# A change to a kernel

A Trainium2 kernel in Tile. Each change is traced through the code before it is run; then its result is given, and at the end why.

## The inputs

From the reference program:

~~~python
D_MODEL = 1024
BATCH = 1
SEQ = 1024
DEPTH = 1
GRID_W = 64
CTX_LEN = 256
MLSTM_HEADS = 4
MLSTM_DH = 128
MLSTM_W = MLSTM_HEADS * MLSTM_DH
MLSTM_CHUNK = 64
QK_CONV = 3
N_GATES = 4 * MLSTM_HEADS
ATTN_HEADS = 8
KV_HEADS = 2
ATTN_DH = 64
ATTN_W = ATTN_HEADS * ATTN_DH
KV_W = KV_HEADS * ATTN_DH
GQA_GROUP = ATTN_HEADS // KV_HEADS
WINDOW = 128
ATTN_BLOCK = 128
ROPE_BASE = 10000.0
ROPE_AXIS_PAIRS = ATTN_DH // 4
MIX_W = MLSTM_W + ATTN_W
IN_SPLITS = (2 * MLSTM_W, 3 * MLSTM_W, 4 * MLSTM_W, 4 * MLSTM_W + N_GATES,
             4 * MLSTM_W + N_GATES + ATTN_W, 4 * MLSTM_W + N_GATES + ATTN_W + KV_W)
IN_COLS = 4 * MLSTM_W + N_GATES + ATTN_W + 2 * KV_W
D_FF = 2816
FFN_CONV = 3
EPS = 1e-6
POOL_WINDOWS = (2, 4, 8, 16)
POOL_GROUP = D_MODEL // 8
POOL_WIDTH = len(POOL_WINDOWS) * POOL_GROUP
DIL_PAIRS = ((128, 1), (512, 4), (2048, 16))
DIL_HEADS_PER_GROUP = 4
DIL_HEADS = len(DIL_PAIRS) * DIL_HEADS_PER_GROUP
DIL_HEAD_DIM = 64
REL_BUCKETS = 32
def setup_inputs(seed=0):
    out = dict(first_inputs(seed))
    for name, value in second_inputs(seed + 1).items():
        if name != "x":
            out[name + "_2"] = value
    return out
def setup_inputs(seed=0):
    import zlib
    import numpy as np
    out = dict(_drawn_inputs(seed))
    spreads = {}
    factors = {'ctx': 2.746,
     'norm_mix': 8.0,
     'norm_ffn': 7.132,
     'qk_conv_b': 64.0,
     'mlstm_norm': 8.0,
     'attn_sink': 8.0,
     'ffn_conv_b': 8.0,
     'attn_norm_g_2': 4.157,
     'pool_scale_2': 6.547,
     's5_a_re_2': 64.0,
     's5_a_im_2': 28.352,
     's5_log_dt_2': 30.144,
     's5_b_re_2': 40.448,
     's5_b_im_2': 39.688,
     's5_c_re_2': 40.776,
     's5_c_im_2': 39.776,
     'ffn_norm_g_2': 13.094,
     'final_norm_g_2': 8.019,
     'rel_bias_2': 3.092}
    for name, (base, spread) in spreads.items():
        noise = np.random.default_rng([zlib.crc32(name.encode()), seed]).standard_normal(out[name].shape)
        drawn = base * np.exp(spread * noise) if base else spread * noise
        out[name] = jnp.asarray(drawn.astype(out[name].dtype))
    for name, factor in factors.items():
        out[name] = (out[name] * factor).astype(out[name].dtype)
    return out
~~~

## The kernel

This version passes the check below. Parts that the changes do not touch are left out, as marked.

~~~python
# ... lines 1 to 5 stand in the diff
from concourse import mybir
F32 = mybir.dt.float32
F32R = mybir.dt.float32r
BF16 = mybir.dt.bfloat16
AF = mybir.ActivationFunctionType
ALU = mybir.AluOpType
AX = mybir.AxisListType
PSUM = bass.MemoryType.PSUM
DRAM = bass.MemoryType.DRAM
P = 128
D = 1024
T = 1024
HT = 512
KC = D // P
SLOT = 8 * 129
# ... lines 21 to 25 left out
NF = 22
DOWN = (4, 4, 4, 4, 2, 4)
# ... lines 28 to 40 left out
def const_f32():
    parts = []
    idx = np.arange(P)
    ident = np.eye(P)
    parts.append(("ident", ident))
    parts.append(("nident", -ident))
    parts.append(("rev", ident[::-1]))
    parts.append(("triu", (idx[:, None] <= idx[None, :]) * 1.0))
    parts.append(("tril", (idx[:, None] >= idx[None, :]) * 1.0))
# ... lines 50 to 53 left out
    parts.append(("wmask", np.concatenate([z, z, prev, z, nxt], 1)))
    p = np.arange(P)
    d_, i_, h_ = p // 64, (p % 64) // 4, p % 4
    parts.append(("sel8", (d_ * 4 + h_)[:, None] == np.arange(8)[None, :]))
    parts.append(("oh16", i_[:, None] == np.arange(16)[None, :]))
    selt = np.zeros((P, P))
    selt[:8] = ((d_ * 4 + h_)[:, None] == np.arange(8)[None, :]).T
    parts.append(("sel8t", selt))
    parts.append(("mfwd", np.where(q > c, NEG, 0.0)))
    parts.append(("mbwd", np.where(q < c, NEG, 0.0)))
    off = 0
    arrs = []
    for n, a in parts:
# ... lines 67 to 86 left out
def dil_tables():
    oh = np.zeros((3, 32, 384), np.float32)
    neg = np.full((3, 4, 384), NEG, np.float32)
    for g, unit in enumerate((1, 4, 16)):
# ... lines 91 to 113 left out
def layout(i):
    A = {}
# ... lines 116 to 118 left out
    A["c"] = np.ascontiguousarray(i["c"].reshape(1, D))
    A["c_ctx"] = np.ascontiguousarray(i["c_ctx"].reshape(1, D))
    A["w_ada"] = np.ascontiguousarray(i["w_ada"][0].T.reshape(48, P, D))
    A["b_ada"] = cols(i["b_ada"][0])
    w_in = i["w_in"][0]
    W = 512
    o = 0
    qm, km, vm, om = (w_in[:, j * W : (j + 1) * W] for j in range(4))
    o = 4 * W
# ... lines 128 to 135 left out
    qa = qa.reshape(D, 8, 64)[:, perm].reshape(D, 512)
# ... lines 137 to 166 left out
    w2 = i["w_in_2"][0]
# ... lines 168 to 222 left out
class Kern:
    def __init__(self, ctx, tc, A, OUT, dbg):
        self.ctx, self.tc, self.nc, self.A, self.OUT, self.dbg = ctx, tc, tc.nc, A, OUT, dbg
# ... lines 226 to 228 left out
        self.wp = pool("wp", 2)
        self.s4 = pool("s4", 31)
        self.sm = pool("sm", 3)
        self.mm = pool("mm", 1, space=PSUM)
        self.turn = 0
        self.ax = pool("ax", 4, space=PSUM)
        self.dp = pool("dp", 1, space=DRAM)
    def nm(self, s):
        self.n += 1
        return f"{s}_{self.n}"
    def big(self, name="t", dt=F32):
        return self.slot(name, dt)[:, 0:T]
    def slot(self, name="t", dt=F32):
        return self.s4.tile([P, SLOT], dt, tag="s4", name=self.nm(name))
    def small(self, w, name="c", bufs=None):
        return self.sm.tile([P, w], F32, tag=f"sm{w}", name=self.nm(name), bufs=bufs or 4)
    def pmm(self, turn=None):
        i, self.turn = (self.turn, 1 - self.turn) if turn is None else (turn, self.turn)
        return self.mm.tile([P, T], F32, tag=f"mm{i}", name=self.nm("mm"))
# ... lines 248 to 255 left out
    def fill(self, fp, bufs=1, turn=None, raw=False):
# ... lines 257 to 264 left out
        self.gd, self.raw, self.todo = {}, set(), [(b, m) for b in range(4) for m in range(KC)]
        nc, cp, A = self.nc, self.cp, self.A
# ... lines 267 to 292 left out
    def split_w(self, w, to=None):
        n = w.shape[-1]
        if to is not None:
            hi, lo = to[:, 0:n], to[:, HT : HT + n]
            self.split(w, hi, lo)
            return [[t[:, c : c + P] for c in range(0, n, P)] for t in (hi, lo)]
        hi = self.wp.tile([P, HT], F32R, tag="wh", name=self.nm("wh"), bufs=4)[:, :n]
        lo = self.wp.tile([P, HT], F32R, tag="wl", name=self.nm("wl"), bufs=4)[:, :n]
        self.split(w, hi, lo)
        return [[t[:, c : c + P] for c in range(0, n, P)] for t in (hi, lo)]
    def gemm(self, hi, lo, targets, first=True, last=True, k0=0, **kw):
        nc = self.nc
        n = len(targets[0][1])
        for k in range(n):
            wh, wl = hi[k0 + k], lo[k0 + k]
# ... lines 308 to 325 left out
    def split(self, src, hi, lo, scale=None):
        nc = self.nc
        if scale is None:
            first = nc.scalar.activation(hi, src, AF.Copy)
            nc.vector.tensor_tensor(lo, src, hi.bitcast(F32), ALU.subtract)
        else:
            first = nc.scalar.activation(hi, src, AF.Copy, scale=scale)
            nc.vector.scalar_tensor_tensor(lo, src, scale, hi.bitcast(F32), ALU.mult, ALU.subtract)
        return first
# ... lines 335 to 343 left out
        for _ in range(3):
# ... lines 345 to 348 left out
    def sumsq(self, acc, x, first, g=None, eng=None):
# ... lines 350 to 397 left out
    def norm_split(self, x, r, g, s, hi, lo, eng=None, low=None):
# ... lines 399 to 414 left out
        nc, A = self.nc, self.A
# ... lines 416 to 432 left out
    def block1_mix(self):
        nc, tc, A = self.nc, self.tc, self.A
# ... lines 435 to 437 left out
        pp = ex2.enter_context(tc.tile_pool(name="b1p", bufs=1))
# ... lines 439 to 463 left out
        wa = []
# ... lines 465 to 474 left out
        raw = []
# ... lines 476 to 481 left out
        def products(i, k):
            hi, lo = early[i]
            self.gemm(hi, lo, [(pe[i][h], hh2[h][k : k + 1], hl2[h][k : k + 1]) for h in range(2)], first=k == 0, last=k == KC - 1, k0=k)
        with tc.manual_schedule():
# ... lines 486 to 500 left out
            for i in range(3):
                w = self.wp.tile([P, D], F32, tag="w", name=self.nm("w"), bufs=3)
                nc.sync.dma_start(w, A["w_fm1"][8 + i])
                raw.append(w)
# ... lines 505 to 537 left out
        after = ExitStack()
        after.enter_context(tc.issue_after(self.last.ins))
        nc.sync.dma_start(self.const[:, P:], A["const"][:, P:])
        csilc = self.ada_setup(pp, "c_ctx")
        spill = {}
        cos, sin = self.big("cos"), self.big("sin")
        def project(m, ch=None, cl=None):
            hi, lo = self.load_w(A["w_fm1"][m], D)
# ... lines 546 to 585 left out
        qad = self.dp.tile([4, P, T], F32, name="qad")
        for m in (12, 13, 14, 15):
            ps, _ = project(m)
            nc.sync.dma_start(qad[m - 12], rope(ps))
            for i in range(4):
                c = (m - 12) * 2 + i % 2 + 8 * (i // 2)
                w = self.wp.tile([P, D], F32, tag="w", name=self.nm("wa"), bufs=3) if i % 2 else pp.tile([P, D], F32, tag="wtl", name=self.nm("wa"), bufs=4)
                self.ada_cols(c, csilc, self.adaC, w, not i % 2)
        ch, cl = [], []
        cht = [self.big("ch", F32R) for _ in range(2)]
        clt = [self.big("cl", F32R) for _ in range(2)]
# ... lines 597 to 604 left out
        def token_weights(c0, cw, per):
            wth, wtl = [], []
            for k0 in range(0, KC, per):
                nk = min(per, KC - k0)
                w = self.wp.tile([P, nk * cw], F32, tag="w", name=self.nm("wt"), bufs=3)
                nc.sync.dma_start(w.rearrange("p (k c) -> p k c", k=nk), A["w_tm"][k0 : k0 + nk, :, c0 : c0 + cw].rearrange("k p c -> p k c"))
                hi, lo = self.slot("wth", F32R)[:, : nk * cw], pp.tile([P, T], F32R, tag="wtl", name=self.nm("wtl"), bufs=4)[:, : nk * cw]
                self.split(w, hi, lo)
# ... lines 613 to 616 left out
        t = self.big("kcs")[:, :NCTX]
        nc.scalar.activation(t, pc, AF.Copy)
        kcd = self.dp.tile([P, NCTX], F32, name="kcd")
        nc.sync.dma_start(kcd, t)
        tw = token_weights(*groups[0])
        spill[16] = self.spill("ka", rope(ps))
        gb = ep.tile([P, 16], F32, name="gb")
# ... lines 624 to 629 stand in the diff
            nc.vector.memset(t[:, :, :, 128:129], 1.0)
            vx += [t[:, 0], t[:, 1]]
        for g, (c0, cw, per) in enumerate(groups):
            wth, wtl = token_weights(c0, cw, per) if g else tw
            for b in range(10):
                ps = self.pax()
                pa = ps[:, :cw]
                for k in range(KC):
                    if b < 2:
                        a = ch[k][:, b * P : (b + 1) * P], cl[k][:, b * P : (b + 1) * P]
                    else:
                        a = hh[k][:, (b - 2) * P : (b - 1) * P], hl[k][:, (b - 2) * P : (b - 1) * P]
                    nc.tensor.matmul(pa, lhsT=a[0], rhs=wth[k], start=k == 0, stop=False)
                    nc.tensor.matmul(pa, lhsT=a[0], rhs=wtl[k], start=False, stop=False)
# ... lines 644 to 649 stand in the diff
                nc.vector.tensor_copy(v, ps[:, 128:256])
                va.append(v)
                ib = 1 - b if b < 2 else 11 - b
                for d, i in ((0, b), (1, ib)):
                    nc.vector.tensor_tensor(
                        G[:, :, d, i, :],
                        ps[:, 256 + 8 * d : 264 + 8 * d].rearrange("p (g h) -> p g h", g=2),
# ... lines 657 to 662 stand in the diff
        win = self.window(ep, qad, spill[16], kcd, va)
        for m in range(8):
            if m == 6:
                next(lstm)
            if m == 5:
                next(win)
# ... lines 669 to 677 left out
            for _ in range(4):
                c = later.pop(0)
                self.ada_cols(c, csil, self.adaT, self.wp.tile([P, D], F32, tag="w", name=self.nm("wa"), bufs=3))
# ... lines 681 to 687 left out
        ys, first = {}, self.load_w(A["w_out"][0], D)
        for h in range(2):
            for k in order:
# ... lines 691 to 693 left out
                self.split(ym[k][:, sl], ys[k][0][:, sl], ys[k][1][:, sl])
        yh, yl = ([[ys[k][i][:, h * HT : (h + 1) * HT] for k in order] for h in range(2)] for i in range(2))
        ex.close()
        xs = [self.big("x") for _ in range(KC)]
        def out(m, h):
            x = xs[m][:, h * HT : (h + 1) * HT]
            nc.sync.dma_start(x, A["xT"][m * P : (m + 1) * P, h * HT : (h + 1) * HT])
            hi, lo = self.load_w(A["w_out"][m], D) if m or h else first
            ps = self.pmm()[:, 0:HT]
            self.gemm([hi[k] for k in order], [lo[k] for k in order], [(ps, yh[h], yl[h])])
            nc.vector.scalar_tensor_tensor(x, ps, self.adaT[:, 16 + m : 17 + m], x, ALU.mult, ALU.add)
        return self.finish(xs, out, lambda k: (self.adaT[:, 32 + k : 33 + k], self.adaT[:, 24 + k : 25 + k]))
    def finish(self, xs, out, gain):
# ... lines 707 to 709 left out
        xd = [self.dp.tile([P, T], F32, name=self.nm("xf"), tag=self.nm("xf")) for _ in range(KC)]
        def norm(k, sl, eng, row=None):
            x = xs[k][:, sl]
            g, s = gain(k)
            row = r[:, sl] if row is None else row
            if s is None:
# ... lines 716 to 719 left out
        B = {}
        for sl in (L, R):
            for m in range(KC):
                out(m, 0 if sl is L else 1)
# ... lines 724 to 726 left out
                if sl is R:
                    norm(m, L, nc.vector)
                    if m % 4 == 0:
                        B[("B11", "B21")[m // 4]] = hi, lo = self.half_tiles(4, "bh"), self.half_tiles(4, "bl")
                    self.split(xs[m][:, L], hi[m % 4], lo[m % 4])
            row = self.rstd(r[:, sl], acc[:, sl])
        return xd, B, self.factors(xs, B, norm, row)
    def factors(self, xs, B, norm, row):
        nc = self.nc
        L, R = slice(0, HT), slice(HT, T)
        sub = lambda eng, o, x, y: eng.tensor_tensor(o, x, y, ALU.subtract)
        pairs = list(zip(xs[:4], xs[4:]))
        def split(name, k, t):
            if k % 2 == 0:
                pair = [self.half_tiles(2, n) for n in ("bh", "bl")]
                for i in range(2):
                    B.setdefault(name, ([], []))[i].extend(pair[i])
            hi, lo = B[name]
            self.split(t, hi[k], lo[k])
        for k, (x, y) in enumerate(pairs):
# ... lines 747 to 749 left out
            split("T1", k, t)
        yield
        for k, (x, y) in enumerate(pairs):
            norm(k + 4, R, nc.vector)
            sub(nc.vector, x[:, R], y[:, R], x[:, R])
            split("B22", k, y[:, R])
        yield
        for k, (x, y) in enumerate(pairs):
            nc.vector.tensor_tensor(x[:, L], x[:, R], x[:, L], ALU.add)
            split("T2", k, x[:, L])
        yield
        for k, (x, y) in enumerate(pairs):
            sub(nc.vector, y[:, L], y[:, L], x[:, L])
            split("T3", k, x[:, R])
        yield
# ... lines 765 to 783 stand in the diff
        if first is None:
            ps = self.pmm()
            pa, pc = ps[:, 0:HT], ps[:, HT:T]
        else:
            pa, pc = first
# ... lines 789 to 796 stand in the diff
        if pc is None:
            pc = self.pax()
        prod(pc, a12, "B21")
        add(a0, pc, a0)
        yield
# ... lines 802 to 808 stand in the diff
        def p6():
            prod(pa, s2, "T2", first=False, last=False)
# ... lines 811 to 834 stand in the diff
            nc.vector.tensor_tensor(y[:, 0:HT], y[:, 0:HT], v0, ALU.mult)
            nc.vector.tensor_tensor(y[:, HT:T], y[:, HT:T], v1, ALU.mult)
# ... lines 837 to 843 stand in the diff
            for i in g:
                next(i)
        next(steps)
        for i in g:
            next(i)
        cur = run(3)
        for _ in range(6):
            next(cur)
        for j in range(4, NF):
# ... lines 853 to 860 stand in the diff
    def down(self, fp, W, xd, yd, add):
        nc = self.nc
        xs = []
        L, R = slice(0, HT), slice(HT, T)
        big = lambda: fp.tile([P, T], F32, tag="g", name=self.nm("g"), bufs=8)
        def build(j0, pn, B):
            n = pn // 2
            new = self.big if j0 <= DOWN[0] else big
            def put(name, k, t):
                if name not in B:
                    if n == 1:
                        u = self.big("bf", F32R)
                        B[name] = [u[:, L]], [u[:, R]]
                    elif n == 2:
                        B[name] = self.half_tiles(n, "bh"), self.half_tiles(n, "bl")
                    else:
                        us = [self.big("bf", F32R) for _ in range(n)]
                        B[name] = [u[:, L] for u in us], [u[:, R] for u in us]
                hi, lo = B[name]
                self.split(t, hi[k], lo[k])
            ts = []
            for k in range(n):
                x, y = new(), new()
                for sl in (L, R):
                    nc.sync.dma_start(x[:, sl], yd[j0 + k][:, sl])
                nc.sync.dma_start(y, yd[j0 + n + k])
                ts.append((x, y))
            sub = lambda o, x, y: nc.gpsimd.tensor_tensor(o, x, y, ALU.subtract)
            each = list(enumerate(ts))
            for k, (x, y) in each:
                put("B11", k, x[:, L])
            yield
            for k, (x, y) in each:
                t = self.sm.tile([P, HT], F32, tag="it", name=self.nm("t1"), bufs=2)
                sub(t, x[:, R], x[:, L])
                put("T1", k, t)
            yield
            for k, (x, y) in each:
                sub(x[:, R], y[:, R], x[:, R])
                nc.gpsimd.tensor_tensor(x[:, L], x[:, R], x[:, L], ALU.add)
                put("T2", k, x[:, L])
            yield
            for k, (x, y) in each:
                put("B21", k, y[:, L])
            yield
            for k, (x, y) in each:
                put("B22", k, y[:, R])
            yield
            for k, (x, y) in each:
                put("T3", k, x[:, R])
            yield
            for k, (x, y) in each:
                sub(y[:, L], y[:, L], x[:, L])
                put("T4", k, y[:, L])
            yield
        def plain(j0, pn, B):
            for j in range(pn):
                hi, lo = (fp.tile([P, T], F32R, tag="g", name=self.nm("g"), bufs=8) if j0 and j < 3 else self.big("g", F32R) for _ in range(2))
                for tag, sl in (("it", L), ("dt", R)):
                    y = self.sm.tile([P, HT], F32, tag=tag, name=self.nm("y"), bufs=2)
                    nc.sync.dma_start(y, yd[j0 + j][:, sl])
                    self.split(y, hi[:, sl], lo[:, sl])
                for a, b in zip(("hi", "lo"), (hi, lo)):
                    B.setdefault(a, []).append(b)
                yield
        def row(m, j0, pn, B):
            hi, lo = self.load_w(W[m, :, j0 * P : (j0 + pn) * P], pn * P)
            ps = self.pmm()
            self.gemm(hi, lo, self.xtargets(ps, self.halves(B["hi"]), self.halves(B["lo"])))
            add(m, xs[m], ps)
        def pair(m, j0, pn, B):
# ... lines 932 to 934 left out
            def cut(t):
                hi, lo = self.split_w(t)
                n = pn // 2
                return [(hi[i : i + n], lo[i : i + n]) for i in range(0, len(hi), n)]
            def fetch():
                w = self.wp.tile([P, D], F32, tag="w", name=self.nm("w"), bufs=3)
                nc.sync.dma_start(w[:, : 4 * c].rearrange("p (a c) -> p a c", a=2), W[m : m + 5 : 4, :, j0 * P : (j0 + pn) * P].rearrange("a p c -> p a c"))
                v["A1"], v["A2"] = ws = w[:, : 2 * c], w[:, 2 * c : 4 * c]
                v["a11"], v["a12"], v["a21"], v["a22"] = (t[:, i * c : (i + 1) * c] for t in ws for i in range(2))
            def sums():
                t = v["t"] = big()
                v["s1"], v["s2"], v["s3"] = t[:, 0:c], t[:, c : 2 * c], v["a11"]
                comb(v["s1"], v["a21"], v["a22"], ALU.add)
                comb(v["s2"], v["s1"], v["a11"], ALU.subtract)
            def sums2():
                comb(v["s3"], v["a11"], v["a21"], ALU.subtract)
                comb(v["a21"], v["a12"], v["s2"], ALU.subtract)
# ... lines 952 to 957 left out
            def cut4():
                (v["S3"],) = cut(v["s3"])
            def prod(bank, a, b, q, **k):
# ... lines 961 to 967 left out
                self.gemm(*v[a], [(ps,) + tuple(B[b])], skip_group_check=True, **k)
# ... lines 969 to 971 left out
            return list(zip(PREP, (fetch, sums, cut1, cut2, sums2, cut3, cut4))) + [
                (0, lambda: prod("a", "A11", "B11", 0, last=False)),
                (1, lambda: prod("b", "S1", "T1", 3, last=False)),
                (3, lambda: prod("a", "S2", "T2", 1, first=False, last=False)),
                (4, lambda: prod("c", "A12", "B21", 0)),
                (5, lambda: prod("b", "S4", "B22", 1, first=False)),
                (6, lambda: prod("a", "S3", "T3", 3, first=False, last=False)),
                (9, lambda: prod("a", "A22", "T4", 2, first=False)),
            ]
        plan, j0, at = [], 0, 0
        B = {}
        make = lambda i: plain if i in PLAIN or i == len(DOWN) - 1 else build
        first = make(0)(0, DOWN[0], B)
        for i, pn in enumerate(DOWN[:-1]):
            if i in PLAIN:
                for m in range(KC):
                    plan.append((at + pn * m, lambda a=(m, j0, pn, B): row(*a)))
                at += pn * KC
            else:
                for m in range(4):
                    plan += [(at + 7 * m + t, f) for t, f in pair(m, j0, pn, B)]
                at += 28
            j0, B = j0 + pn, {}
            nxt = make(i + 1)
            when = LAST if i + 2 == len(DOWN) else BUILD
            nxt = nxt(j0, DOWN[i + 1], B)
            plan += [(at + t - 0.5, lambda nxt=nxt: next(nxt, None)) for t in when]
        plan.sort(key=lambda p: p[0])
        for _ in first:
# ... lines 1001 to 1004 left out
        for _, f in plan:
# ... lines 1006 to 1020 left out
    def window(self, ep, qd, kd, kcd, va):
        nc, A = self.nc, self.A
# ... lines 1023 to 1025 left out
        for v in range(2):
            raw, hi, lo = self.big("kr"), self.big("kh", F32R), self.big("kl", F32R)
# ... lines 1028 to 1030 left out
        raw, t = self.big("kr"), self.big("kc", F32R)
# ... lines 1032 to 1036 left out
        def queries(n, v):
            raw, t = (self.wp.tile([P, 512], d, tag="wl", name=self.nm("q"), bufs=4) for d in (F32, F32R))
# ... lines 1039 to 1051 left out
        def scores(n, v):
            lo_, hi_ = span(n)
            nk = 2 + hi_ - lo_
            W = nk * P
# ... lines 1056 to 1060 left out
            for j in range(4):
# ... lines 1062 to 1070 left out
                    s = self.mp.tile([P, 640], F32, tag="ws", name=self.nm("ws"), bufs=5)
                sw, pw, mask = s[:, :W], ps[:, :W], self.c("wmask")[:, :W]
                if n == 0:
                    o = CONST_W["wmask"][0]
                    mask = self.const[:, o : o + 768].rearrange("p (a c) -> p a c", a=2)[:, :, 0:256]
                    sw, pw = (t.rearrange("p (a c) -> p a c", a=2) for t in (sw, pw))
# ... lines 1077 to 1095 left out
                t = self.wp.tile([P, 512], F32, tag="wh", name=self.nm("pt"), bufs=4)
# ... lines 1097 to 1144 left out
    def mlstm(self, ep, km, kc, qm, vx, so, G):
# ... lines 1146 to 1217 left out
        for h in range(4):
# ... lines 1219 to 1245 left out
            yield
            st = []
            for d in range(2):
                S = self.slot("st").rearrange("p (n e) -> p n e", n=8)
                prev = None
                for i0 in range(0, 9, 3):
                    pp = self.pax()
                    for i in range(i0, i0 + 3):
                        o = (i - i0) * 129
                        n = blk(d, i)
                        nc.tensor.matmul(pp[:, o : o + 129], lhsT=kw[d][n], rhs=vx[n][:, h, :], start=True, stop=True)
                    for i in range(i0, i0 + 3):
                        o = (i - i0) * 129
                        c = col(d, i, h)
                        if i == 0:
                            dst = self.mp.tile([P, 129], F32, tag="st0", name=self.nm("st0"), bufs=2)
                            nc.vector.tensor_copy(dst, pp[:, o : o + 129])
                        else:
                            dst = S[:, i - 1, :]
                            nc.vector.scalar_tensor_tensor(dst, prev, ast[:, c : c + 1], pp[:, o : o + 129], ALU.mult, ALU.add)
                        prev = dst
                st.append(S)
            yield
# ... lines 1269 to 1272 left out
            for half in range(2):
# ... lines 1274 to 1277 left out
                for d in range(2):
                    pd = self.pax()
                    for j in range(4):
                        c = col(d, blk(d, half * 4 + j + 2), h)
                        for i, part in enumerate((Mh, Ml)):
                            nc.tensor.matmul(
                                pd[:, j * P : (j + 1) * P],
                                lhsT=nid[:, c : c + 1].to_broadcast([P, P]),
                                rhs=part,
# ... lines 1287 to 1290 left out
                    it = self.sm.tile([P, 512], F32, tag="it", name=self.nm("it"), bufs=2)
                    dt = self.sm.tile([P, 512], F32, tag="dt", name=self.nm("dt"), bufs=2)
                    for j in range(4):
                        c = col(d, blk(d, half * 4 + j + 2), h)
                        nc.scalar.activation(it[:, j * P : (j + 1) * P], pd[:, j * P : (j + 1) * P], AF.Exp, bias=m0b[:, c : c + 1])
# ... lines 1296 to 1301 left out
                    nc.vector.tensor_tensor(QI[d][:, sl], qm[h][:, sl], it, ALU.mult)
            yield
# ... lines 1304 to 1330 left out
            yield
# ... lines 1332 to 1350 left out
            yield sg
    def block1_ffn(self, xd, B, steps):
        nc, tc, A = self.nc, self.tc, self.A
        with tc.tile_pool(name="f1", bufs=1) as fp:
            cw = fp.tile([P, 4 * NF], F32, name="fcw")
            nc.sync.dma_start(cw, A["ffn_conv"])
            def hidden(j, a):
                c = lambda i: cw[:, i * NF + j : i * NF + j + 1]
                y = self.big("y")
                nc.scalar.activation(y, a, AF.Identity, scale=c(1), bias=c(3))
                nc.vector.scalar_tensor_tensor(y[:, 1:T], a[:, 0 : T - 1], c(0), y[:, 1:T], ALU.mult, ALU.add)
# ... lines 1362 to 1368 stand in the diff
            kept = {}
            def out(m, h):
                if h == 0 and m < 4:
                    kept[m] = w(m, fp.tile([P, T], F32R, name=self.nm("wk")))
                hi, lo = kept[m] if m < 4 else w(m)
                ps = self.pmm()[:, 0:HT]
                self.gemm(hi, lo, [(ps, gh[h], gl[h])])
                add(m, xs[m][:, h * HT : (h + 1) * HT], ps)
            self.block2_norm(xs, out)
    def block2_norm(self, xs, out):
        nc, A = self.nc, self.A
        gg = self.gg
        self.xh = [self.big("xh", F32R) for _ in range(KC)]
        self.xl = [self.big("xl", F32R) for _ in range(KC)]
        self.xd = [self.dp.tile([P, T], F32, name=self.nm("xd"), tag=f"xd{k}") for k in range(KC)]
# ... lines 1384 to 1388 left out
        self.first = []
        def early(m):
            hi, lo = self.load_w(A["w_sbqk"][m], D)
            ps = self.pax()
            self.gemm(hi, lo, [(ps, self.xh2[0], self.xl2[0])])
            self.first.append((ps, hi, lo))
# ... lines 1395 to 1424 left out
    def tm_weights(self, src, cw, pool=None):
        nc = self.nc
        wh, wl = [], []
        per = T // cw
        for k0 in range(0, KC, per):
            w = self.wp.tile([P, T], F32, tag="w", name=self.nm("wt"), bufs=3)
            nc.sync.dma_start(w.rearrange("p (k c) -> p k c", k=per), src[k0 : k0 + per].rearrange("k p c -> p k c"))
            hi, lo = ((pool or self.s4).tile([P, T] if pool else [P, SLOT], F32R, tag=f"{n}{k0}" if pool else "s4", name=self.nm(n))[:, 0:T] for n in ("wth", "wtl"))
            self.split(w, hi, lo)
            wh += [hi[:, j * cw : (j + 1) * cw] for j in range(per)]
            wl += [lo[:, j * cw : (j + 1) * cw] for j in range(per)]
        return wh, wl
    def tm_gemm(self, ps, tok, wh, wl):
        nc = self.nc
        for k in range(KC):
            a, b = tok(self.xh[k]), tok(self.xl[k])
            nc.tensor.matmul(ps, lhsT=a, rhs=wh[k], start=k == 0, stop=False)
            nc.tensor.matmul(ps, lhsT=a, rhs=wl[k], start=False, stop=False)
            nc.tensor.matmul(ps, lhsT=b, rhs=wh[k], start=False, stop=k == KC - 1)
    def spill(self, name, t):
        d = self.dp.tile([P, T], F32, name=self.nm(name), tag=self.nm(name))
        self.nc.sync.dma_start(d, t)
        return d
    def stick(self):
        nc, tc, A = self.nc, self.tc, self.A
        out = []
        vs = []
        def heads(h):
            r = []
            for m in (h, 4 + h):
                hi, lo = self.big("sqh", F32R), self.big("sql", F32R)
                scale = 128 ** -0.5 if m < 4 else None
                if h:
                    wh, wl = self.load_w(A["w_sbqk"][m], D)
                    ps = self.pmm(1)
                    self.gemm(wh, wl, self.xtargets(ps, self.xh2, self.xl2))
                    last = self.split(ps, hi, lo, scale=scale)
                else:
                    ps, wh, wl = self.first.pop(0)
                    self.split(ps, hi[:, 0:HT], lo[:, 0:HT], scale=scale)
                    ps = self.pmm(m // 4)[:, 0:HT]
                    self.gemm(wh, wl, [(ps, self.xh2[1], self.xl2[1])])
                    last = self.split(ps, hi[:, HT:T], lo[:, HT:T], scale=scale)
                r += [hi, lo]
            return r, last
        with tc.tile_pool(name="sbv", bufs=1) as vp:
            wh, wl = self.tm_weights(A["w_sbv"], 512, vp)
            qk, last = heads(0)
            with tc.issue_after(last.ins):
                pre = nc.scalar.preload_act_table_set("natural_log_exp_and_others")
            for b in range(8):
# ... lines 1476 to 1478 left out
                self.tm_gemm(ps, lambda x: x[:, b * P : (b + 1) * P], wh, wl)
# ... lines 1480 to 1482 left out
        with tc.tile_pool(name="sb", bufs=1) as fp:
# ... lines 1484 to 1488 left out
            nc.vector.tensor_tensor(m01, self.ones, self.c("tril"), ALU.subtract)
            mneg = fp.tile([P, P], BF16, name="mneg")
            nc.vector.tensor_scalar(mneg, self.c("tril"), NEG, None, ALU.mult)
            def chain(h, Q, qh, ql, kh, kl, po, o):
# ... lines 1493 to 1524 left out
                    w = self.sm.tile([P, HT], F32, tag="it" if kb % 2 else "dt", name=self.nm("w"), bufs=2)[:, :N]
# ... lines 1526 to 1535 left out
            for h in range(4):
                o = self.big("osb")
                pc = self.pmm(0)
                run = [chain(h, Q, *qk, pc[:, Q * HT : (Q + 1) * HT], o) for Q in range(2)]
                for _ in run[0]:
                    pass
                if h < 3:
                    qk, _ = heads(h + 1)
# ... lines 1544 to 1550 left out
    def dilated(self):
        nc, tc, A = self.nc, self.tc, self.A
        ID = self.c("ident")
        out = []
        with tc.tile_pool(name="dl", bufs=1) as fp:
# ... lines 1556 to 1579 left out
            for g, dil in enumerate((1, 4, 8)):
# ... lines 1581 to 1590 left out
                if g == 0:
                    wh, wl = self.tm_weights(A["w_dv0"], 256)
# ... lines 1593 to 1604 left out
                def turn(m):
                    for i in range(2):
                        pp = self.pax()
# ... lines 1608 to 1629 left out
                for n in range(8):
                    prev = n > 0 if g == 0 else (n % 2 == 1 if g == 1 else False)
                    k0, c0 = ((n - 1) * P, 0) if prev else (n * P, P)
                    W = 256 - c0
                    sl = slice(n * P, (n + 1) * P)
                    s4 = fp.tile([P, 4, 256], F32, tag="ds", name=self.nm("ds"), bufs=2)
# ... lines 1636 to 1651 left out
                    for c in range(c0, 256, P):
                        pp = self.pax()
# ... lines 1654 to 1656 left out
                        t = self.sm.tile([P, 512], F32, tag="it" if c else "dt", name=self.nm("dpt"), bufs=2)
# ... lines 1658 to 1715 left out
            for g in range(3):
                nc.vector.tensor_tensor(es[g], es[g], den, ALU.mult)
                parts = [fp.tile([32, P], F32R, tag="c_e" + n, name=self.nm("e"), bufs=2) for n in "hl"]
# ... lines 1719 to 1740 left out
    def s5(self):
        nc, tc, A = self.nc, self.tc, self.A
# ... lines 1743 to 1745 left out
        with tc.tile_pool(name="s5", bufs=1) as fp:
            X = [self.big("X").rearrange("p (g k c) -> p g k c", g=8, k=8) for _ in range(4)]
            wh, wl = self.tm_weights(A["w_s5"], 512)
# ... lines 1749 to 1755 left out
            pa = fp.tile([P, 65], F32, name="pa")
# ... lines 1757 to 1833 left out
            pw = lambda n: fp.tile([P, 32, 9], F32, name=n)
# ... lines 1835 to 1858 left out
            B = self.slot("B")[:, 0:1024].rearrange("p (v g c) -> p v g c", v=2, g=32)
# ... lines 1860 to 1998 left out
            for q, d in enumerate(y5d):
# ... lines 2000 to 2002 left out
                self.split(t, hi, lo)
# ... lines 2004 to 2023 left out
    def pool(self, fp, out):
        nc, A = self.nc, self.A
        rec = fp.tile([P, 16], F32, name="rec")
        nc.sync.dma_start(rec, A["pool_rec"])
        wp = fp.tile([P, 4, P], F32, name="pw")
        nc.sync.dma_start(wp, A["pool_w"].rearrange("g c d -> c g d"))
        for g in range(4):
            hi, lo = self.load_w(A["w_pool"][g], D)
# ... lines 2032 to 2036 left out
            for e in range(g + 1):
                k = 1 << e
                n = self.big("ws")
# ... lines 2040 to 2044 left out
            nc.vector.tensor_tensor(s[:, 0:w], s[:, 0:w], u[:, 0:w], ALU.subtract)
            nc.vector.scalar_tensor_tensor(s[:, w:T], s[:, w:T], 1.0 / w, u[:, w:T], ALU.mult, ALU.subtract)
            yield
            for c in range(2):
                py, sl = self.pax(), slice(c * HT, (c + 1) * HT)
                nc.tensor.matmul(py, lhsT=wp[:, g, :], rhs=s[:, sl], start=True, stop=True)
# ... lines 2051 to 2053 left out
            yield
    def gate(self, g, b, m, turn=None, raw=False):
        hi, lo = self.load_w(self.A["w_gate"][b, m], D)
        pg = self.pmm(turn)
        self.gemm(hi, lo, self.xtargets(pg, self.xh2, self.xl2))
        self.nc.scalar.activation(g, pg, AF.Copy if raw else AF.Tanh, scale=0.5)
    def branch(self, b):
        yh, yl = [], []
        for d in self.ys[b]:
# ... lines 2063 to 2065 left out
            self.split(t, hi, lo, scale=0.5 if b == 3 else None)
# ... lines 2067 to 2069 left out
    def merge(self, gd):
        nc, tc, A, ys = self.nc, self.tc, self.A, self.ys
        ex = ExitStack()
        fp = ex.enter_context(tc.tile_pool(name="mg", bufs=8))
        mg, ws = [], []
        for n, b in enumerate(ORDER):
            yh, yl = self.branch(b) if n else self.yb
            for m in range(KC):
                g = self.big("g")
                if (b, m) in gd:
                    nc.sync.dma_start(g, gd[b, m])
                    if (b, m) in self.raw:
# ... lines 2082 to 2084 left out
                while len(ws) < min(4 * KC, n * KC + m + (2 if (b, m) in gd else 1)):
                    i, j = divmod(len(ws), KC)
                    i = ORDER[i]
                    ws.append(self.load_w(A[f"w_br{i}"][j], len(ys[i]) * P))
                hi, lo = ws[n * KC + m]
# ... lines 2090 to 2098 left out
        mh = [self.half_tiles(KC, "mh") for _ in range(2)]
        ml = [self.half_tiles(KC, "ml") for _ in range(2)]
        for m in range(KC):
            self.dump(f"mg{m}", mg[m])
            for h in range(2):
                self.split(mg[m][:, h * HT : (h + 1) * HT], mh[h][m], ml[h][m], scale=0.5)
        ex.close()
        xs = [self.big("x") for _ in range(KC)]
        def proj(m, h):
            x = xs[m][:, h * HT : (h + 1) * HT]
            nc.sync.dma_start(x, self.xd[m][:, h * HT : (h + 1) * HT])
            hi, lo = self.load_w(A["w_out2"][m], D)
            ps = self.pmm()[:, 0:HT]
            self.gemm(hi, lo, [(ps, mh[h], ml[h])])
            nc.vector.tensor_tensor(x, ps, x, ALU.add)
        return self.finish(xs, proj, lambda k: (self.smc("ffn_norm", k), None))
    def block2_ffn(self, xd, B, steps):
        nc, tc, A = self.nc, self.tc, self.A
        with tc.tile_pool(name="f2", bufs=1) as fp:
# ... lines 2118 to 2124 stand in the diff
            def norm(k, sl):
                x = xs[k][:, sl]
                nc.vector.scalar_tensor_tensor(x, x, self.smc("final_norm_2", k), r[:, sl], ALU.mult, ALU.mult)
                nc.sync.dma_start(self.OUT["outT"][k * P : (k + 1) * P, sl], x)
            prev, ws, wk = None, [], [self.big("wk", F32R) for _ in range(KC)]
            for h, c0, cw in ((0, 0, 512), (1, 0, 256), (1, 256, 256)):
                sl = slice(h * HT + c0, h * HT + c0 + cw)
                for m in range(KC):
                    if h == 0:
                        while len(ws) < min(KC, m + 3):
                            ws.append(w(len(ws), wk[len(ws)]))
                    hi, lo = ws[m]
# ... lines 2137 to 2150 left out
def build(nc, tc, A, OUT, dbg=None):
# ... lines 2152 to 2159 left out
def kernel(**inputs):
    import concourse.bacc as bacc
    from concourse.bass_utils import run_bass_kernel_spmd
    arrays = layout({n: np.asarray(v) for n, v in inputs.items()})
    nc = bacc.Bacc("TRN2", target_bir_lowering=False, num_devices=1, dynamic_dma_scratch_size=2048)
    A, maps = {}, {}
    for n, a in arrays.items():
        maps[f"in_{n}_dram"] = a
        A[n] = nc.dram_tensor(f"in_{n}_dram", a.shape, mybir.dt.from_np(a.dtype), kind="ExternalInput").ap()
    out = nc.dram_tensor("out_0_dram", (D, T), F32, kind="ExternalOutput").ap()
# ... lines 2170 to 2173 left out
~~~

## The check

Each version is built for the chip and then run in the instruction-level simulator with its race detector on. The run must end, and the outputs must be finite and agree with the reference within bounds. A version can fail by a data race, a semaphore race, a deadlock, NaN or inf, wrong values, a read of memory that it has not written, or a refusal by the build. The simulator fills memory that was never written with NaN and refuses most reads of bytes that still belong to an earlier tile. Tile gives a tile its slot at its first write; tiles of one tag take their slots in the order in which the code first writes them, while other ready work may be reordered; a deadlock over slots is found when the kernel is built. The race detector takes semaphore waits and drains, with what follows from them, as order. Queue order serves between TensorE's matmuls and transposes, except in the row-tile case below; on another engine it does not order a compute instruction's write after an earlier compute instruction's read, whatever the distance. It also counts as data races, when nothing orders them, two engines on one PSUM bank and 32-partition quadrant, reads included; two matmuls from different row tiles of one tiling mode into one bank and quadrant; and two Pool instructions in which different Q7 cores both read or both write the same 16 partitions, the cores being counted from each operand's start partition. A wait on an engine's compute instruction covers its earlier compute instructions. Most reads of SBUF or PSUM bytes last written under another tensor's name are refused, padding included.

## Change 1, to the kernel above

~~~diff
--- before.py
+++ after.py
@@ -1,5 +1,6 @@
 import math
 from contextlib import ExitStack
+from itertools import chain
 import numpy as np
 import concourse.bass as bass
 import concourse.tile as tile
@@ -624,6 +625,14 @@
         nc.sync.dma_start(gb, A["gate_b"][0].partition_broadcast(P))
         G = ep.tile([P, 2, 2, 16, 4], F32, name="G")
         nc.vector.memset(G, 0.0)
+        self.pre = []
+        part = lambda n: pp.tile([P, D], F32, tag="pw" + n, name=self.nm("pw"))
+        pre = chain.from_iterable(
+            self.presplit(
+                self.pre, A["w_up"][j], A["w_up"][NF + j], lambda i: part(str(i)), lambda: part("s")[:, 0:HT], lambda: [self.sm.tile([P, HT], F32R, tag=n, name=self.nm("p" + n), bufs=2) for n in ("it", "dt")]
+            )
+            for j in range(3)
+        )
         vx, va = [], []
         for b in range(5):
             t = self.slot("vx").rearrange("p (b h e) -> p b h e", b=2, h=4)
@@ -644,6 +653,7 @@
                     nc.tensor.matmul(pa, lhsT=a[1], rhs=wth[k], start=False, stop=k == KC - 1)
                 if c0 == 0:
                     nc.scalar.activation(vx[b][:, 0:3, 0:128], pa.rearrange("p (h e) -> p h e", h=3), AF.Copy)
+                    next(pre, None)
                     continue
                 nc.scalar.activation(vx[b][:, 3, 0:128], ps[:, 0:128], AF.Copy)
                 v = ep.tile([P, P], F32, tag="va", name=self.nm("va"), bufs=10)
@@ -657,6 +667,9 @@
                         gb[:, 8 * d : 8 * d + 8].rearrange("p (g h) -> p g h", g=2),
                         ALU.add,
                     )
+                next(pre, None)
+        for _ in pre:
+            pass
         later = list(range(16, 48))
         km, qm, kc = [], [], []
         lstm = self.mlstm(ep, km, kc, qm, vx, [spill[m] for m in range(8, 12)], G)
@@ -765,19 +778,65 @@
         for k, (x, y) in enumerate(pairs):
             split("T4", k, y[:, L])
         yield
-    def pair(self, fp, wa, wv, B, hidden, out, first=None):
+    def presplit(self, pre, wa, wv, raw, temp, parts):
         nc = self.nc
-        w = self.wp.tile([P, D], F32, tag="w", name=self.nm("w"), bufs=3)
+        D = self.dp.tile([P, 7, 2, HT], F32, name=self.nm("pre"), tag=self.nm("pre"))
+        w, w2 = raw(0), raw(1)
         nc.sync.dma_start(w, wa)
-        w2 = fp.tile([P, D], F32, tag="w2", name=self.nm("w2"), bufs=3)
         nc.sync.dma_start(w2, wv)
-        a11, a12, a21, a22 = w[:, 0:HT], w[:, HT:D], w2[:, 0:HT], w2[:, HT:D]
-        def combine(x, y, op):
+        a11, a12, a21, a22 = w[:, 0:HT], w[:, HT:], w2[:, 0:HT], w2[:, HT:]
+        op = lambda o, x, y, f: nc.gpsimd.tensor_tensor(o, x, y, f)
+        names = []
+        def put(name, t):
+            hi, lo = parts()
+            self.split(t, hi, lo)
+            for i, a in enumerate((hi, lo)):
+                nc.sync.dma_start(D[:, len(names), i, :], a.bitcast(F32))
+            names.append(name)
+        pre.append((D, names))
+        put("a11", a11)
+        s = temp()
+        op(s, a21, a22, ALU.add)
+        yield
+        put("a12", a12)
+        yield
+        put("s1", s)
+        op(s, s, a11, ALU.subtract)
+        yield
+        put("s2", s)
+        op(a12, a12, s, ALU.subtract)
+        op(a11, a11, a21, ALU.subtract)
+        yield
+        put("s4", a12)
+        yield
+        put("s3", a11)
+        yield
+        put("a22", a22)
+        yield
+    def pair(self, fp, wa, wv, B, hidden, out, first=None, pre=None):
+        nc = self.nc
+        if pre:
+            a11, a12, a21, a22 = "a11", "a12", None, "a22"
+        else:
+            w = self.wp.tile([P, D], F32, tag="w", name=self.nm("w"), bufs=3)
+            nc.sync.dma_start(w, wa)
+            w2 = fp.tile([P, D], F32, tag="w2", name=self.nm("w2"), bufs=3)
+            nc.sync.dma_start(w2, wv)
+            a11, a12, a21, a22 = w[:, 0:HT], w[:, HT:D], w2[:, 0:HT], w2[:, HT:D]
+        def combine(name, x, y, op):
+            if pre:
+                return name
             t = fp.tile([P, HT], F32, tag="ws", name=self.nm("ws"), bufs=8)
             nc.gpsimd.tensor_tensor(t, x, y, op)
             return t
         def prod(ps, w, b, first=True, last=True):
-            hi, lo = self.split_w(w)
+            if pre:
+                parts = [self.wp.tile([P, HT], F32R, tag=n, name=self.nm(n), bufs=4) for n in ("wh", "wl")]
+                for i, t in enumerate(parts):
+                    nc.sync.dma_start(t.bitcast(F32), pre[0][:, pre[1].index(w), i, :])
+                hi, lo = ([t[:, c : c + P] for c in range(0, HT, P)] for t in parts)
+            else:
+                hi, lo = self.split_w(w)
             self.gemm(hi, lo, [(ps,) + B[b]], first=first, last=last, skip_group_check=True)
         add = lambda out, x, y: nc.vector.tensor_tensor(out, x, y, ALU.add)
         copy = lambda x, ps: nc.scalar.activation(x, ps, AF.Copy)
@@ -789,8 +848,8 @@
         a = fp.tile([P, T], F32, tag="a", name=self.nm("a"), bufs=3)
         v1 = fp.tile([P, HT], F32, tag="v", name=self.nm("v"), bufs=3)
         a0, a1 = a[:, 0:HT], a[:, HT:T]
-        s1 = combine(a21, a22, ALU.add)
-        s2 = combine(s1, a11, ALU.subtract)
+        s1 = combine("s1", a21, a22, ALU.add)
+        s2 = combine("s2", s1, a11, ALU.subtract)
         prod(pa, a11, "B11", last=False)
         copy(a0, pa)
         yield
@@ -802,7 +861,7 @@
         pb = self.pax()
         prod(pb, s1, "T1", last=False)
         copy(v1, pb)
-        s4 = combine(a12, s2, ALU.subtract)
+        s4 = combine("s4", a12, s2, ALU.subtract)
         yield
         def p3():
             prod(pb, s4, "B22", first=False)
@@ -811,24 +870,27 @@
             copy(a1, pa)
         if first is None:
             p6()
-            s3 = combine(a11, a21, ALU.subtract)
+            s3 = combine("s3", a11, a21, ALU.subtract)
             yield
             p3()
         else:
             p3()
-            s3 = combine(a11, a21, ALU.subtract)
+            s3 = combine("s3", a11, a21, ALU.subtract)
             yield
             p6()
         add(a1, pb, a1)
-        y = hidden(a) if first is None else None
+        if first is None:
+            y = hidden(a)
         yield
         prod(pa, s3, "T3", first=False, last=False)
         add(v1, pa, v1)
+        if first is not None:
+            y = hidden(a)
         yield
         prod(pa, a22, "T4", first=False)
-        out(y or hidden(a), pa, v1)
+        out(y, pa, v1)
         yield
-    def up(self, fp, W, B, steps, hidden):
+    def up(self, fp, W, B, steps, hidden, pre, then=None):
         nc = self.nc
         out = []
         def gated(y, v0, v1):
@@ -837,7 +899,7 @@
             out.append(self.spill("y", y))
         run = lambda j, *first: self.pair(fp, W[j], W[NF + j], B, lambda a: hidden(j, a), gated, *first)
         p, q = self.pmm(), self.pmm()
-        g = [run(0, (p[:, 0:HT], q[:, HT:T])), run(1, (p[:, HT:T], None)), run(2, (q[:, 0:HT], None))]
+        g = [run(i, f, pre[i]) for i, f in enumerate(((p[:, 0:HT], q[:, HT:T]), (p[:, HT:T], None), (q[:, 0:HT], None)))]
         for n in range(6):
             if n > 1:
                 next(steps)
@@ -853,8 +915,10 @@
             new = run(j)
             next(new)
             next(cur)
-            for _ in range(5):
+            for n in range(5):
                 next(new)
+                if then and j > 4 and n in (1, 3):
+                    next(then, None)
             cur = new
         next(cur)
         return out
@@ -1362,7 +1426,20 @@
                 nc.vector.scalar_tensor_tensor(y[:, 0 : T - 1], a[:, 1:T], c(2), y[:, 0 : T - 1], ALU.mult, ALU.add)
                 nc.scalar.activation(y, y, AF.Gelu_apprx_tanh)
                 return y
-            yd = self.up(fp, A["w_up"], B, steps, hidden)
+            pre2 = []
+            then = chain.from_iterable(
+                self.presplit(
+                    pre2,
+                    A["w_up2"][j],
+                    A["w_up2"][NF + j],
+                    lambda i: fp.tile([P, T], F32, tag="w2", name=self.nm("w2"), bufs=3) if i else self.wp.tile([P, T], F32, tag="w", name=self.nm("w"), bufs=3),
+                    lambda: fp.tile([P, HT], F32, tag="ws", name=self.nm("ws"), bufs=8),
+                    lambda: [self.sm.tile([P, HT], F32R, tag=n, name=self.nm("p" + n), bufs=2) for n in ("it", "dt")],
+                )
+                for j in range(3)
+            )
+            yd = self.up(fp, A["w_up"], B, steps, hidden, self.pre, then)
+            self.pre = pre2
         with tc.tile_pool(name="f1d", bufs=1) as fp:
             add = lambda m, x, ps: nc.vector.scalar_tensor_tensor(x, ps, self.adaT[:, 40 + m : 41 + m], x, ALU.mult, ALU.add)
             xs, gh, gl, w = self.down(fp, A["w_down"], xd, yd, add)
@@ -2118,7 +2195,7 @@
             def hidden(j, a):
                 nc.scalar.activation(a, a, AF.Silu)
                 return a
-            yd = self.up(fp, A["w_up2"], B, steps, hidden)
+            yd = self.up(fp, A["w_up2"], B, steps, hidden, self.pre)
         with tc.tile_pool(name="f2d", bufs=1) as fp:
             xs, gh, gl, w = self.down(fp, A["w_down2"], xd, yd, lambda m, x, ps: nc.vector.tensor_tensor(x, ps, x, ALU.add))
             acc, r = self.big("acc"), self.big("r")
~~~

### Trace

1. The diff in order.
 - `chain` is imported from itertools.
 - `block1_mix`: generator `pre` runs three `presplit` calls, with tags pw0, pw1, pws in `pp`, `it`/`dt` in `sm`, and DRAM tiles in `dp`. It is advanced in the token loop, then drained.
 - `presplit` is new. It loads two weight rows, forms seven operands, splits each, and stores hi and lo to DRAM [P, 7, 2, 512].
 - `pair`: with `pre`, no w/w2 loads. `prod` loads wh/wl from DRAM.
 - `pair`: for `first` pairs, `y = hidden(a)` moves from the T4 step into the T3 step.
 - `up`: passes `pre[i]` to the first three pairs and advances `then` for j > 4.
 - `block1_ffn` and `block2_ffn`: `then` is built over w_up2, and `self.pre` is passed.

2. Names. Could the local `D = self.dp.tile(...)` in `presplit` break a slice? Its slices are `w[:, HT:]`, with no use of D as a number. `part` and `pair` use the global 1024. The nested `def chain` in `stick` is local to `stick`. Closed.

3. Generator counts. `presplit` yields after a11+s, a12, s1, s2, s4, s3, a22: 7 each, 21 for three. In block 1, `for _ in pre` drains whatever remains, so all seven names are present. In block 2, j = 5..21 gives 17 trips of two, or 34 calls, above the 22 needed to exhaust it. `self.pre = pre2` is set after `up` returns and holds three entries.

4. Arithmetic of the operands. s1 = a21+a22; `op(s, s, a11, subtract)` gives s2 after s1 has been split; then a12 - s2 gives s4, after a12 was split; a11 - a21 gives s3, after a11 was split and after s2 read it. a22 is untouched. These match `combine`. The in-place Pool writes follow the split's reads in program order, and Tile records that dependence. Each name's index is `len(names)` before the append, so a11 is 0 and a22 is 6, and `pre[1].index(w)` finds the same row. Values agree.

5. DMA legality. Both sides are F32 by `bitcast`, so there is no cast on sync. The Trainium skill allows casts only on the GpSimd path, and none is made here. The rows read are exactly those written under the same DRAM tile. Pool works on SBUF only. Closed.

6. Tags `w`, `w2`, `ws` under `then`. At the start of pair j+1, w2 is live for pair j (a22 pending), for the presplit, and for j+1 itself: 3 of bufs=3. Pair j-1 has already run its last step, because `next(cur)` precedes the five-step loop. For `ws`, a presplit holds one and the pairs hold at most about six, below 8. A new presplit opens only after the previous one's last use. These close.

7. `it`/`dt`, bufs=2, [P, 512] at 4 bytes: the same size as the other users. Each hi/lo is released by its DMA and the subtract. No cyclic hold.

8. Space in `pp`: three 4 KiB tiles are added. The pool total cannot be formed because the other sizes are left out.

9. The moved `hidden(a)`. In block 1 it does `y = self.big("y")`, an `s4` slot first written by the Identity activation. Does that slot still fit where it is now taken? The steps of a `first` pair are: 1 B11, 2 B21, 3 T1, 4 p3 with B22, 5 p6 with T2, 6 T3, 7 T4. The loop of `up` runs `next(steps)` from n = 2: n=2 T1, n=3 B22, n=4 T2, n=5 T3. After the loop, `next(steps)` builds T4 and each pair takes its seventh step. So the three y tiles are now first written at n = 5, before T4 is built.

10. Slots of `s4`, 31 in total. Each B name has 4 chunks of 512 columns for hi and 4 for lo. `half_tiles` is in left-out lines. Its use with HT-wide pieces, two per call in `factors`, fits one 1032-wide slot per pair, hence 4 slots a name. Seven names take 28, leaving 3, which matches 31 with three y tiles in the old final step.

11. Count after the T3 step of `factors`. B11, B21, T1, B22, T2, T3 hold 24. The four `x` of `pairs` end there: `sub(y[:, L], y[:, L], x[:, L])` and `split("T3", k, x[:, R])` are their last reads. The four `y` of `pairs` stay for `split("T4", k, y[:, L])`. That is 28. Before the change, T4 at k=0 takes 2 (30), two xs are freed after k=1 (28), k=2 takes 2 (30), and the end is 28. That fits in 31.

12. With the change, y0, y1, y2 are written between, so 28 + 3 = 31 and nothing is free. T4 at k=0 then wants one slot for hi and one for lo. Who could release one?
 - The six B names are read by every later pair j up to 21.
 - The four xs wait for the T4 split itself.
 - y0..y2 are read by `gated`, with `pa` after `prod(pa, a22, "T4")`, and then spilled; that product needs T4.

So T4 waits for a slot and every holder waits for T4.

13. Could the scheduler write T4 before the y tiles? Tiles of one tag are first written in code order, and the y activations come first in the code. Their input `a` is complete by step 5, so nothing else holds them back. In block 2, `hidden` is in place (`Silu` on `a`) and takes no slot, so only block 1 is affected.

14. Data check of the move: `a0` is finished at step 2 and `a1` at step 5 by `add(a1, pb, a1)`, so values would be right if slots existed.

15. Weighing. The presplit paths close on order and values. The slot count of `s4` in block 1 exceeds 31 by at least one at T4, on every schedule, provided `half_tiles` draws from `s4`, which the figure of 28 + 3 supports. The forecast is a slot deadlock found at build.

Verdict before the run: it deadlocks (chance of passing: 13 in 100).

### Result

The version deadlocked.

~~~text
DeadlockException: Deadlock detected!
Tile w2_1522_7312 (needed by I-7314, InstDMACopy from kernel.py::786) is waiting for a slot of tag 'w2' of pool 'f1' (bufs=3); all of that tag's slots are held by w2_1451_6961, w2_1474_7084, w2_1501_7227.
Tile ws_1505_7232 (needed by I-7233, InstTensorTensor from kernel.py::830) is waiting for a slot of tag 'ws' of pool 'f1' (bufs=8); all of that tag's slots are held by ws_1455_6966, ws_1456_6968, ws_1464_7022, ws_1467_7041, ws_1478_7089, ws_1479_7091, ws_1491_7165, ws_1494_7184.
Tile w_1521_7311 (needed by I-7313, InstDMACopy from kernel.py::785) is waiting for a slot of tag 'w' of pool 'wp' (bufs=3); all of that tag's slots are held by w_1450_6959, w_1473_7082, w_1500_7225.
Tile bh_1434_6887 (needed by I-6889, InstActivation from kernel.py::330) is waiting for a slot of tag 's4' of pool 's4' (bufs=31); all of that tag's slots are held by bh_1298_6110, bh_1299_6111, bh_1330_6294, bh_1331_6295, bh_1385_6585, bh_1389_6599, bh_1401_6666, bh_1403_6678, bh_1411_6736, bh_1413_6744, bh_1421_6806, bh_1423_6814, bl_1300_6112, bl_1301_6113, bl_1332_6296, bl_1333_6297, bl_1386_6586, bl_1390_6600, bl_1402_6667, bl_1404_6679, bl_1412_6737, bl_1414_6745, bl_1422_6807, bl_1424_6815, x_1213_5710, x_1214_5711, x_1215_5712, x_1216_5713, y_1427_6838, y_1430_6860, y_1433_6882.
Tile wh_1459_6987 (needed by I-6989, InstActivation from kernel.py::330) is waiting for a slot of tag 'wh' of pool 'wp' (bufs=4); all of that tag's slots are held by wh_1438_6899, wh_1442_6919, wh_1446_6939, wh_1457_6970.
Tile mm_1452_6963 (needed by I-6974, InstMatmult from kernel.py::312) is waiting for a slot of tag 'mm0' of pool 'mm' (bufs=1); all of that tag's slots are held by mm_1362_6469.
If the tiles on a line above must be live at the same time, raise bufs= for their tag or give some of them another tag.
  line 2247, in kernel: with tile.TileContext(nc) as tc:
~~~

## Trying a fix

Steps 10 to 13 found it: bh_1434, likely T4's first hi tile, waits behind 24 bh/bl tiles, four x tiles and y_1427, y_1430, y_1433, all 31 s4 slots. The other waits follow. The moved `hidden(a)` must return behind the T4 product.

~~~diff
--- before.py
+++ after.py
@@ -885,8 +885,8 @@
         prod(pa, s3, "T3", first=False, last=False)
         add(v1, pa, v1)
+        yield
+        prod(pa, a22, "T4", first=False)
         if first is not None:
             y = hidden(a)
-        yield
-        prod(pa, a22, "T4", first=False)
         out(y, pa, v1)
         yield
~~~

T4 now starts with 28 slots held, peaks at 30 and ends at 28, so the three y tiles fit in 31, as in the passing version. Values are unchanged. The presplits stay, and their w, w2 and ws holds end in program order. What remains open is a fault hidden behind the build's stop, such as the F32R parts brought back by DMA; that risk looks moderate. Chance of passing: 83 in 100.

The patched version passed the check.

The run confirms that the old place of `hidden(a)` fits; the F32R risk raised in the forecast did not show in the check, and the patched version was not run on a chip. The patch cures the fault. The "must" of the forecast is stricter than the slot order: the `next(steps)` after the loop writes T4 before any of the first three pairs takes its seventh step, so by the slot count `hidden(a)` could also stand between the `yield` and the T4 product. That place was not run. It gives up the early activation for the first three pairs, also in block 2, where the in-place Silu takes no slot and, by the slot count, could have stayed early. That bh_1434 is T4's first hi tile rests on the left-out `half_tiles` and on the count in the names, where it follows y_1433 as the build of T4 follows the third `hidden(a)`.

## Why change 1 failed

The rule, from the stated slot order, is that tiles of one tag are first written in code order, so a later tile cannot pass earlier ones; where the tiles written before it fill every slot and none can be released without it, the build deadlocks. Before the change, `out(y or hidden(a), pa, v1)` stood behind the T4 product: T4 had its slots before any of the three y tiles asked for one, and each y tile could then be spilled.

On a chip. The build stops while the instructions are being ordered, so no program exists and nothing reaches a chip.

The trace in hindsight. The forecast was right, and by the real cause. Steps 9 to 13 decided it, and they hold.

Step 10 rested on the left-out `half_tiles`; the 12 `bh` and 12 `bl` holders bear out its four slots per name. Step 6 guessed "at most about six" for `ws`; the message shows eight held, but in a stalled state, and the patched version keeps those lines and passed, so that tag is not the cause. Step 8 left the total of `pp` open; the patched version keeps the same three tiles and built. The trace named no second fault, and the run showed none.

To carry over. When a change moves a call that takes a slot of a shared tag ahead of the step that builds further tiles of that tag, recount the held slots at the new place and check whether any holder can be released without the tiles still to be built.
